# A change to a kernel

A Trainium2 kernel in raw Bass. Each change is traced through the code before it is run; then its result is given, and at the end why.

## The inputs

From the reference program:

~~~python
D_MODEL = 1024
BATCH = 1
SEQ = 256
DEPTH = 2
DEC_BATCH = 8
DEC_SEQ = 8
PAST_LEN = 2048
PAGE_SIZE = 128
BRANCH_W = D_MODEL
N_BRANCH = 3
D_FF = ((8 * D_MODEL // 3 + 127) // 128) * 128
CHUNK = 128
EPS = 1e-6
RET_HEADS = 8
RET_DK = BRANCH_W // RET_HEADS
RET_DV = BRANCH_W // RET_HEADS
RET_GN_EPS = 1e-5
ROPE_BASE = 10000.0
SSM_HEADDIM = 64
SSM_HEADS = BRANCH_W // SSM_HEADDIM
SSM_GROUPS = 2
SSM_STATE = 128
CONV_W = 4
CONV_DIM = BRANCH_W + 2 * SSM_GROUPS * SSM_STATE
RWKV_HEADDIM = 64
RWKV_HEADS = BRANCH_W // RWKV_HEADDIM
LORA_W = 64
LORA_A = 64
LORA_G = 128
RWKV_PROJ = 3 * BRANCH_W + LORA_W + LORA_A + LORA_G
RWKV_GN_EPS = 64e-5
N_MEM = 256
X_HEADS = 4
X_HEAD_DIM = D_MODEL // X_HEADS
RET_PROJ = 4 * BRANCH_W
SSM_PROJ = BRANCH_W + CONV_DIM + SSM_HEADS
GATE_PROJ = N_BRANCH * D_MODEL
PROJ = RET_PROJ + SSM_PROJ + RWKV_PROJ + GATE_PROJ
PROJ_SPLITS = [RET_PROJ, RET_PROJ + SSM_PROJ, RET_PROJ + SSM_PROJ + RWKV_PROJ]
~~~

The reference program's inputs, by name, type and shape:

~~~text
x_prompt: float32 [1, 256, 1024]
x_sample: float32 [8, 8, 1024]
mem_prompt: float32 [1, 256, 1024]
state_ret: float32 [2, 8, 8, 128, 128]
state_ssm: float32 [2, 8, 16, 64, 128]
state_conv: float32 [2, 8, 3, 1536]
state_rwkv: float32 [2, 8, 16, 64, 64]
state_shift: float32 [2, 8, 1, 3328]
cache_mem_k: float32 [2, 8, 256, 4, 256]
cache_mem_v: float32 [2, 8, 256, 4, 256]
ffa_norm: float32 [2, 1024]
ffa_w1: float32 [2, 1024, 2816]
ffa_w3: float32 [2, 1024, 2816]
ffa_w2: float32 [2, 2816, 1024]
mix_norm: float32 [2, 1024]
w_in: float32 [2, 1024, 13072]
ssm_conv_w: float32 [2, 4, 1536]
ssm_conv_b: float32 [2, 1536]
ssm_dt_bias: float32 [2, 16]
ssm_a_log: float32 [2, 16]
ssm_d: float32 [2, 16]
ssm_norm: float32 [2, 1024]
rwkv_mu: float32 [2, 3328]
rwkv_w0: float32 [2, 1024]
rwkv_w_w2: float32 [2, 64, 1024]
rwkv_a0: float32 [2, 1024]
rwkv_w_a2: float32 [2, 64, 1024]
rwkv_w_g2: float32 [2, 128, 1024]
rwkv_k_k: float32 [2, 1024]
rwkv_k_a: float32 [2, 1024]
rwkv_r_k: float32 [2, 16, 64]
rwkv_lnx_g: float32 [2, 1024]
rwkv_lnx_b: float32 [2, 1024]
w_branch: float32 [2, 3, 1024, 1024]
w_out: float32 [2, 1024, 1024]
xattn_norm: float32 [2, 1024]
mem_norm: float32 [2, 1024]
xattn_wq: float32 [2, 1024, 1024]
xattn_wk: float32 [2, 1024, 1024]
xattn_wv: float32 [2, 1024, 1024]
xattn_wo: float32 [2, 1024, 1024]
ffb_norm: float32 [2, 1024]
ffb_w1: float32 [2, 1024, 2816]
ffb_w3: float32 [2, 1024, 2816]
ffb_w2: float32 [2, 2816, 1024]
final_norm: float32 [1024]
~~~

## The kernel

This version passes the check below. Parts that the changes do not touch are left out, as marked.

~~~python
from contextlib import ExitStack, nullcontext
import math
import numpy as np
import concourse.bass as bass
from concourse import mybir
from concourse.alu_op_type import AluOpType as ALU
F32, F32R = mybir.dt.float32, mybir.dt.float32r
ACT = mybir.ActivationFunctionType
AX_X = mybir.AxisListType.X
P = 128
D = 1024
KT = D // P
L = 2
TP = 256
NS, SL = 8, 8
T = TP + NS * SL
DFF = 2816
FT = DFF // P
# ... lines 19 to 23 left out
CB = 12
# ... lines 25 to 44 left out
BASE = {}
# ... lines 46 to 62 left out
TOKQ = [0, 1, 8, 7]
# ... lines 64 to 67 left out
def constants():
# ... lines 69 to 74 left out
    pos = np.concatenate([np.arange(TP), np.tile(PAST + np.arange(SL), NS)]).astype(np.float32)
# ... lines 76 to 82 left out
    same = s // SL == t // SL
    first = -two((s // 2 == t // 2) & (s % 2 == 0) & (t % 2 == 1))
# ... lines 85 to 92 left out
    c["seqcol"] = two(np.arange(64)[:, None] // SL == np.arange(NS)[None, :])
    seqrow = (np.arange(NS)[:, None] == np.arange(64)[None, :] // SL)
    c["seqrow"] = np.tile(seqrow.reshape(1, -1), (P, 1))
    c["own4"] = i[:, None] % 32 // SL == np.arange(4)[None, :]
# ... lines 97 to 99 left out
    r[:TP:C64] = 0
    r[TP::SL] = 0
    c["reset64"] = np.tile(r, (P, 1))
    r = np.ones(T)
    r[:TP:P] = 0
    r[TP::SL] = 0
    c["reset128"] = np.tile(r, (P, 1))
    lg = np.log1p(-np.exp2(-5.0 - np.arange(8, dtype=np.float64)))
    c["kdec"] = np.exp((P - 1.0 - i)[:, None] * lg[None, :])
    c["s_kdec"] = np.exp((SL - 1.0 - i % SL)[:, None] * lg[None, :])
    c["sdec"] = np.tile(np.exp(P * lg), (P, 1))
    c["s_sdec"] = np.tile(np.exp(SL * lg), (P, 1))
    return c
def ret_constants():
# ... lines 114 to 119 left out
    ds = np.where((i >= j) & (i // SL == j // SL), np.exp(np.maximum(i - j, 0) * h), 0.0) * dk
# ... lines 121 to 147 left out
    def mark(self, ins, marks, name):
        value = marks.hit(name)
        ins.then_inc(marks.sem, 1)
        self.eng.wait_ge(marks.sem, value)
# ... lines 152 to 172 left out
def rwkv_steps(engine):
    out = []
    for c in range(NCH + 1):
        def add(name, eng):
            if eng == engine:
                out.extend((c, name, g) for g in GROUPS)
        if engine == "P":
            out.extend((c, name, g) for g in GROUPS for name in ("tokens", "products"))
        if engine == "V":
            out.extend((c, name, g) for g in GROUPS for name in ("lower", "masked"))
        add("tokens", "A")
        if c and engine == "A":
            out.extend((c - 1, "scaled", g) for g in GROUPS)
        for m in levels_of(c):
            add(("ux", m), "P")
            add(("y", m), "V")
            add(("xy", m), "P")
            add(("x", m), "V")
            if c < NCH and engine == "P" and m in RHS_AT:
                out.extend((c, name, RHS_AT.index(m)) for name in ("cross", "rhs"))
        if c == NCH:
            add("read", "P")
            add("reads", "V")
            if engine == "P":
                out.extend((c, name, g) for g in GROUPS for name in ("cross", "rhs"))
        add("g", "A")
        add("solve", "P")
        add("sa", "A")
        add("out", "P")
        if c < NCH:
            add("y", "A")
        add("done", "V")
    if engine == "V":
        out += two_ahead("only", "updated", KT)
    if engine == "P":
# ... lines 208 to 214 stand in the diff
                    (tb, "read"), (tb, "y", 2), (tb, "y", 3)]
            out += [(tb, "update")] if tb < 2 else []
            out += [(tb, "yt")]
        if engine == "V":
            out += [(tb, "tr"), (tb, "xw")] + [(tb, "score", q) for q in range(4)] + [(tb, "y")]
            out += [(tb, "state"), (tb + 1, "cumd")] if tb < 2 else []
            out += [("only", 0), ("only", 1)] if tb == 2 else []
            out += [(tb, "yf")] + (["cm"] if tb == 1 else [])
        if engine == "A":
            out += [(tb, "exp", 0), (tb, "exp", 1), (tb, "tr"), (tb, "exp", 2), (tb, "exp", 3)]
    if engine == "P":
        out += [("update", 0), "sum"] + [("update", j) for j in range(1, 4)]
    if engine == "V":
        out += ["gate", ("updated", 0), ("updated", 1), ("only", 2), ("updated", 2), ("updated", 3), ("only", 3),
                "done"] + [("updated", t) for t in range(4, NS)]
    if engine == "A":
        out += ["z", "sq", "root"]
    return out
def ret_steps(engine):
    if engine == "A":
        return ["silu"] + [("tr", tb) for tb in range(3)]
    out = ["qd"] if engine == "V" else []
    out += [("tr", tb) for tb in range(3)]
    steps = [(tb, q) for tb in range(3) for q in range(2)]
    for m in range(6):
        out += [(*steps[m], "score")]
        out += [(*steps[m - 1], "out")] if 0 < m < 5 else []
        out += ["qm"] if m == 2 and engine == "V" else []
    out += [("only", 0), ("only", 1)] if engine == "V" else []
    out += [("read", 0), ("read", 1), (2, 0, "out"), (2, 1, "out")]
    for j in range(4):
        out += [("update", j)] + ([("only", j + 2)] if engine == "V" and j < 2 else [])
    return out
UNITS = [("p", t, hd) for t in range(2) for hd in range(NX)] + [("s", b, 0) for b in SAMPLES]
def att_steps(engine):
    n, four = len(UNITS), 2 * NX + 3
    out = {"P": [("v", 0), ("v", 1), ("s", 0), ("s", 1)], "V": [("max", 0), ("max", 1), ("p", 0), ("p", 1)],
           "A": [("v", 0), ("v", 1), ("exp", 0), ("exp", 1)]}[engine]
    for u in range(n + 1):
        if engine == "P":
            out += [s for s in (("t", u), ("s", u + 2), ("o", u - 1)) if 0 <= s[1] < n]
            out += [("turn", four)] if u == four + 2 else []
        if engine == "V":
# ... lines 258 to 262 left out
        if engine == "A":
            out += [("t", u)] if u < n else []
            out += [("exp", u + 2)] if u + 2 < n else []
    out += {"P": [("turn", n - 1)], "V": [("ot", n - 1), ("o", n - 1)], "A": []}[engine]
    return out
def build(nc, ins, outs):
    with ExitStack() as ctx:
        def sem(name):
            return ctx.enter_context(nc.semaphore(name))
# ... lines 272 to 286 left out
        gp = ctx.enter_context(nc.psum_tensor("gemm_banks", [P, RING, 512], F32))
        mp = ctx.enter_context(nc.psum_tensor("mixer_banks", [P, 4, 512], F32))
        def bank(k):
            return mp[:, k, :] if k < 4 else gp[:, k - 4, :]
# ... lines 291 to 293 left out
        def sum_spans():
            return [mp[:].rearrange("p a b -> p (a b)"), gp[:, 0, :]]
        class Region:
            def __init__(self, at=0, end=AW):
                self.at, self.end = at, end
            def __call__(self, *dims):
# ... lines 300 to 303 left out
                return split(v, *dims)
        def split(v, *dims):
            if len(dims) < 2:
                return v
            names = "abcdef"[:len(dims)]
            return v.rearrange(f"p ({' '.join(names)}) -> p {' '.join(names)}", **dict(zip(names, dims)))
        def K(name, lo=0, hi=P):
            a, n = CONST[name]
            return const[lo:hi, a:a + n]
        def PR(name, i=0, parts=P):
            a, _ = PF[name]
            if isinstance(i, int):
                return par[0:parts, a + i:a + i + 1]
            return par[0:parts, bass.ds(i + a, 1)]
        def rep(v, n):
            return v.unsqueeze(1).to_broadcast([v.shape[0], n, v.shape[1]])
        def head_rows(hh):
            return slice(64 * hh, 64 * hh + 64)
        def each(v, n):
            return v.unsqueeze(len(v.shape)).to_broadcast([*v.shape, n])
# ... lines 324 to 342 left out
        gates = [split(arena[:, gates_at + j * KT * T:gates_at + (j + 1) * KT * T], KT, T) for j in (1, 2, 0)]
# ... lines 344 to 376 left out
        XX, KR = R(2, 2, 4, C64), R(KT, 2, C64)
# ... lines 378 to 401 left out
        dts = R(10, T)
        rb = split(flat(dts)[:, 0:KT * T], KT, T)
        tok = R(3, 4, 16)
# ... lines 405 to 413 left out
        dg = R(NS + 2, 16)
# ... lines 415 to 417 left out
        cumd = split(spare[:, 0:16 * P], 16, P)
        edge, edge_part, new_s, new_p = (split(spare[:, a:a + n * CB], CB, *d) for a, n, d in (
            (16 * P, 24, (NS, 3)), (16 * P + 24 * CB, 16, (NS, 2)), (16 * P + 40 * CB, 24, (NS, 3)), (16 * P + 64 * CB, 3, (3,))))
        one_cum = dts[0:48, 4]
        R = Region(AW - KT * T - CB * (NS + 1) * 3, AW - KT * T)
        conv_s = R(CB, NS, 3)
# ... lines 424 to 440 left out
        chunk_done, psum_free = sem("chunk_done"), sem("psum_free")
# ... lines 442 to 447 left out
        rw_saved = sem("rw_saved")
# ... lines 449 to 453 left out
        def arrived(eng, layer, name, count=None):
            s, whole = dma[name]
            eng.wait_ge(s, layer * whole + (whole if count is None else 16 * count))
            eng.sem_inc(waits_taken, 1)
# ... lines 458 to 476 left out
        rw = {e: marks(f"rwkv_{n}", rwkv_steps(e)) for e, n in (("P", "products"), ("V", "vector"), ("A", "copies"))}
# ... lines 478 to 484 left out
        ss = {e: marks(f"ssd_{n}", ssd_steps(e)) for e, n in (("P", "products"), ("V", "vector"), ("A", "scalar"))}
        rt = {e: marks(f"ret_{n}", ret_steps(e)) for e, n in (("P", "products"), ("V", "vector"), ("A", "scalar"))}
        gate_open = marks("gate_sigmoids", [0, 1, 2])
        at = {e: marks(f"att_{n}", att_steps(e)) for e, n in (("P", "products"), ("V", "vector"), ("A", "scalar"))}
        layer_sems = ([chunk_done, psum_free, weights_high, weights_split, high_used, gated, acts_high, acts_low, squared, own_act, own_dve] + w_here + [blocks_zeroed, rw_saved] + fill_stored
# ... lines 490 to 574 left out
        def _(pool):
# ... lines 576 to 578 left out
            def weights(i, unit, pos):
# ... lines 580 to 582 left out
                nc.gpsimd.tensor_tensor(w_low[:, slot], ring[:, pos % RING, 0:D], w_high[:, slot].bitcast(F32),
                                        ALU.subtract).then_inc(weights_split, 1)
# ... lines 585 to 590 left out
            with pool.Fori(0, L) as l:
# ... lines 592 to 602 left out
                pool.dma_start(conv_s, ins["conv"][l]).then_inc(dma["conv_here"][0], 16)
# ... lines 604 to 610 left out
                        pool.wait_ge(rw["V"].sem, rw["V"].value[(c, "done", g)])
                    for b in (2 * c, 2 * c + 1):
                        pool.dma_start(sample_state(b), ins["rwkv"][l, b]).then_inc(dma["rwkv_states_here"][0], 16)
                pool.wait_ge(rw["A"].sem, rw["A"].value[(NCH - 1, "scaled", GROUPS[-1])])
                n += save(outs["p_rwkv"][l], S)
                fill("fill_rwkv", PREP_FILLS + AHEAD, 19)
                pool.wait_ge(rw["V"].sem, rw["V"].value[("updated", KT - 1)])
# ... lines 618 to 622 left out
                pool.sem_inc(rw_saved, 1)
# ... lines 624 to 631 left out
                pool.wait_ge(cv_first.sem, cv_first.value[CB - 1])
# ... lines 633 to 637 left out
                pool.wait_ge(ss["V"].sem, ss["V"].value[(1, "state")])
                n += save(outs["p_ssm"][l], sst)
                for t, b in enumerate(IN_PAIRS):
                    if t == NS // 2:
                        pool.wait_ge(ss["V"].sem, ss["V"].value["done"])
                        pool.dma_start(outs["ssd"], rb).then_inc(dma["ssd_stored"][0], 16)
                    pool.wait_ge(ss["V"].sem, ss["V"].value[("updated", t)])
# ... lines 645 to 652 left out
                pool.wait_ge(rt["V"].sem, rt["V"].value[(1, 1, "out")])
# ... lines 654 to 663 left out
                    pool.wait_ge(rt["V"].sem, rt["V"].value[("update", j)])
# ... lines 665 to 687 left out
                pool.wait_ge(at["P"].sem, at["P"].value[("v", 1)])
# ... lines 689 to 694 left out
                    pool.wait_ge(at["P"].sem, at["P"].value[("s", 2 * NX + b - 6)])
                    load_k(b)
                for b in (5, 6, 7):
                    pool.wait_ge(at["P"].sem, at["P"].value[("o", 2 * NX + b - 5)])
# ... lines 699 to 706 left out
        def _(pe):
# ... lines 708 to 787 left out
            def second_ff(seg):
                b, g0 = BASE[seg], gate_base[seg]
                for c in range(FT):
                    pe.wait_ge(weights_high, RANK[b] + c + 1)
                    slot = (RANK[b] + c) % AHEAD
                    here = [(j, *divmod(c * KT + j, FT)) for j in range(KT)]
# ... lines 794 to 812 left out
            def need(m, name):
                pe.wait_ge(m.sem, m.value[name])
# ... lines 815 to 988 left out
            def ssd():
# ... lines 990 to 1006 left out
                def cum(tb, q):
# ... lines 1008 to 1013 left out
                    here = bank(4 + q % 2)[0:n, :].rearrange("p (a b) -> p a b", b=P)[:, :, 0:n]
# ... lines 1015 to 1256 left out
                for name, u in att_steps("P"):
# ... lines 1258 to 1262 left out
            mm(mp[:, 0, 0:T], K("ones"), nsq[:, 1], start=False, stop=True).then_inc(layer_sums, 1)
# ... lines 1264 to 1293 left out
        def _(act_):
            A_ = Engine(act_, own_act)
            f = nc.scalar.activation
            def need(m, name):
                act_.wait_ge(m.sem, m.value[name])
# ... lines 1299 to 1301 left out
            def weights(i, unit, pos):
                s, slot = pos % RING, RANK[pos] % AHEAD
                act_.wait_ge(w_here[s], i * (16 * unit // RING) + 16 * (pos // RING + 1))
                if RANK[pos] >= AHEAD:
                    act_.wait_ge(high_used, i * unit + (RANK[pos] - AHEAD + 1))
                f(w_high[:, slot], ring[:, s, 0:D], ACT.Copy).then_inc(weights_high, 1)
# ... lines 1308 to 1312 left out
            def high_parts(tag, src, full=None):
                if tag != "ffa":
                    act_.wait_ge(chunk_done, BASE[PAIRS[tag]])
# ... lines 1316 to 1320 left out
            def norm(tag):
                nc.scalar.preload_act_table_set("natural_log_exp_and_others")
                if tag == "ffa":
                    act_.wait_ge(layer_sums, layer + 1)
# ... lines 1325 to 1327 left out
            def square(seg, sq, i, evacuations):
                act_.wait_ge(psum_free, RING + BASE[seg] + evacuations)
# ... lines 1330 to 1334 left out
            def silus(seg):
                b, g0 = BASE[seg], gate_base[seg]
                def silu(i, c):
                    act_.wait_ge(chunk_done, i * RING + (b + c + 1))
# ... lines 1339 to 1341 left out
                    act_.wait_ge(psum_free, i * RING + (RING + b + c + 2))
                    f(act_high[:, i * 2 + c // 2, :], act[:, i * 2 + c // 2, :], ACT.Copy).then_inc(acts_high, 1)
# ... lines 1344 to 1349 left out
                act_.wait_ge(gated, g0 + FT)
# ... lines 1351 to 1360 left out
            def fill(seg, count):
                for c in range(filled[seg], filled[seg] + count):
                    i, pos = FILLS[seg] + c, BASE[seg] + c
                    act_.wait_ge(chunk_done, pos + 1)
                    if i >= STAGES:
                        act_.wait_ge(fill_stored[i % STAGES], 16 * (i // STAGES))
                    f(stage[:, i % STAGES], fill_bank(seg, c), ACT.Copy).then_inc(psum_free, 1)
                    weights(0, RING, pos + AHEAD)
                filled[seg] += count
            def rwkv_columns():
                b = BASE["rwkv"]
                nc.scalar.preload_act_table_set("sigmoid_and_others")
                def gates(i):
                    need(lora_mm, i)
                    A_(f(LW[:, i], bank(0)[:, 0:T], ACT.Sigmoid, bias=PR("w0", i)))
                    A_(f(Aa[:, i], bank(1)[:, 0:T], ACT.Sigmoid, bias=PR("a0", i)))
                    A_(f(rw_g[:, i], bank(2)[:, 0:T], ACT.Copy))
                    A_.mark(f(gain[:, i], Aa[:, i], ACT.Identity, bias=one_less[:, i:i + 1], scale=PR("k_a", i)), lora_act, i)
                def keys(i):
                    act_.wait_ge(psum_free, RING + b + 3 + i)
                    A_(f(Bt[:, i], kk_[:, i], ACT.Copy, scale=PR("k_k", i)))
                    square = f(E3[:, i], kk_[:, i], ACT.Square, scale=PR("k_k", i))
                    A_.mark(square, pre_a, ("squares", i // 4)) if i % 4 == 3 else A_(square)
                for c in range(RT):
                    if c == 2:
                        act_.wait_ge(psum_free, RING + b + 2)
# ... lines 1387 to 1393 left out
                    if c == 16:
                        nc.scalar.preload_act_table_set("exp_and_others")
                        need(pre_v, "c")
                        A_.mark(f(E, LW, ACT.Exp, scale=-math.exp(-0.5)), pre_a, "e")
                    if c == 17:
                        A_.mark(f(LW, LW, ACT.Exp, scale=math.exp(-0.5)), pre_a, "e3")
                        nc.scalar.preload_act_table_set("natural_log")
                    if c == 19:
                        need(pre_v, ("kkmax", 1))
                        A_(f(E3, E3, ACT.Ln, scale=float(1 << 20)))
                    if c == 20:
                        nc.scalar.preload_act_table_set("exp_and_others")
                        A_.mark(f(E3, E3, ACT.Exp, bias=K("eps")[:, 3:4], scale=-0.5), pre_a, "norms")
# ... lines 1407 to 1409 left out
            def gate_copy(c):
                act_.wait_ge(chunk_done, BASE["gates"] + c + 1)
                if c == 6:
                    need(rt["V"], ("only", 3))
                f(gates[0][:, c], gate_bank(c), ACT.Copy).then_inc(psum_free, 1)
            def rw_headnorm(sq, root, eps):
# ... lines 1416 to 1421 left out
                A_(f(r0_, b0, ACT.Ln, bias=eps, scale=1.0 / hsize["rw"]))
                A_(f(r1_, b1, ACT.Ln, bias=eps, scale=1.0 / hsize["rw"]))
                A_(f(b0, r0_, ACT.Exp, scale=-0.5))
                A_.mark(f(b1, r1_, ACT.Exp, scale=-0.5), hn_a, ("rw", "root"))
                fill("fill_rwkv", 3)
            def ret_headnorm(sq, root, eps):
# ... lines 1428 to 1438 left out
                A_(f(r1_, b1, ACT.Ln, bias=eps, scale=1.0 / hsize["ret"]))
                A_.mark(f(r0_, b0, ACT.Ln, bias=eps, scale=1.0 / hsize["ret"]), hn_a, ("ret", "logs"))
                A_.mark(f(root, root, ACT.Exp, scale=-0.5), hn_a, ("ret", "root"))
# ... lines 1442 to 1447 left out
            def rwkv():
                fill("fill_rwkv", PREP_FILLS - 4)
                need(pre_v, "done")
                act_.wait_ge(blocks_zeroed, 1)
                V, A, M = rw["V"], rw["A"], rw["P"]
                for c in range(NCH + 1):
# ... lines 1454 to 1458 left out
                    for g in GROUPS:
# ... lines 1460 to 1462 left out
                        f(Vc[:, gs], vt, ACT.Copy)
                        if c < NCH:
                            f(Ktok[:, gs], kt, ACT.Copy)
                            need(V, (c, "lower", g))
                            A_.mark(f(Btok[:, gs], bt, ACT.Copy, scale=-1.0), A, (c, "tokens", g))
                        else:
                            f(Ktokbd[0:64, gs, 64:128], kt[0:64], ACT.Copy)
                            f(Ktokbd[64:128, gs, 0:64], kt[64:128], ACT.Copy)
                            need(V, (c, "lower", g))
                            f(Btokbd[0:64, gs, 0:64], bt[0:64], ACT.Copy, scale=-1.0)
                            A_.mark(f(Btokbd[64:128, gs, 64:128], bt[64:128], ACT.Copy, scale=-1.0), A, (c, "tokens", g))
                    for g in GROUPS if c else ():
                        need(V, (c - 1, "done", g))
                        for p in range(4 * g, 4 * g + 4):
                            ins_ = f(S[:, p], S[:, p], ACT.Copy, scale=pend[:, p, c - 1:c])
                        A_.mark(ins_, A, (c - 1, "scaled", g))
                    for g in GROUPS:
                        need(M, (c, "rhs", g))
                        A_.mark(f(Gc[:, 4 * g:4 * g + 4], four(g, 0, 256), ACT.Copy), A, (c, "g", g))
                    for g in GROUPS:
                        need(M, (c, "solve", g))
                        A_.mark(f(SAc[:, 4 * g:4 * g + 4], four(g, 2, 0), ACT.Copy), A, (c, "sa", g))
                    for g in GROUPS if c < NCH else ():
                        need(M, (c, "out", g))
                        A_.mark(f(Bt[:, 4 * g:4 * g + 4, tc], four(g, 1, 256), ACT.Copy), A, (c, "y", g))
                rw_headnorm(E, E3, K("eps")[:, 2:3])
            def ssm_columns():
                V, A = ss["V"], ss["A"]
                b = BASE["ssm"]
                silus_at = {4: (0,), 5: (1, 2), 6: (3,), **{c: (c - 2,) for c in range(7, 13)}, 13: (11,)}
                silus_at[6] = (3, 4)
                silus_at[7] = (5,)
# ... lines 1495 to 1500 stand in the diff
                        need(cv_v, i)
                        A_.mark(f(xc[:, i], filtered[:, i % 4], ACT.Silu), cv_a, i)
                for c in range(1 + CB):
                    if AHEAD <= c < 1 + CB - AHEAD:
                        weights(0, RING, b + c + AHEAD)
# ... lines 1506 to 1512 stand in the diff
                            act_.wait_ge(cv_a.sem, cv_a.value[i - 4])
                        A_(f(new_p[:, i], here[:, TP - 3:TP], ACT.Copy))
                        A_(f(new_s[:, i], in_samples(here)[:, :, SL - 3:SL], ACT.Copy))
                        A_.mark(f(filtered[:, i % 4], here[:, 0:T], ACT.Identity, bias=PR("conv_b", i), scale=PR("conv_w", 3 * CB + i)),
# ... lines 1517 to 1530 stand in the diff
                act_.wait_ge(psum_free, evacuated["ssm"])
                silus(1 + CB)
                nc.scalar.preload_act_table_set("exp_and_others")
            def ssd():
                V, A, M = ss["V"], ss["A"], ss["P"]
                need(cv_v, CB - 1)
                A_.mark(f(cumd[32:48], each(K("ident", 32, 48)[:, 32:48], P), ACT.Copy, scale=-1.0), A, "negated")
                fill("fill_ssd", 1)
                for tb, (c0, n) in enumerate(TBS):
                    fill("fill_ssd", 1)
                    for q in range(4):
                        if q == 2:
                            need(V, (tb, "tr"))
                            A_.mark(f(btok[0:n], bank(2)[0:n, 0:2 * P].rearrange("p (a b) -> p a b", b=P), ACT.Copy), A, (tb, "tr"))
                        need(M, (tb, "cum", q))
                        if q >= 2:
                            need(V, (tb, "score", q - 2))
                        here, s = bank(4 + q % 2)[0:n, :].rearrange("p (a b) -> p a b", b=P)[:, :, 0:n], seg[0:n, q % 2, :, 0:n]
                        A_(f(s, here, ACT.Relu, scale=-1.0))
                        A_.mark(f(s, s, ACT.Exp, scale=-1.0), A, (tb, "exp", q))
                        if q % 2:
                            fill("fill_ssd", 1)
                    if tb == 2:
                        arrived(act_, layer, "z_back")
# ... lines 1555 to 1562 left out
            def retention():
                V, A, M = rt["V"], rt["A"], rt["P"]
                arrived(act_, layer, "vg_back")
                act_.wait_ge(psum_free, evacuated["ret"])
                A_.mark(f(qkvg[:, 24:32], qkvg[:, 24:32], ACT.Silu), A, "silu")
                for tb, (c0, n) in enumerate(TBS):
                    need(M, ("tr", tb))
                    A_(f(vtk[0:n, tb, 0:512], bank(6)[0:n, 0:512], ACT.Copy))
                    A_.mark(f(vtk[0:n, tb, 512:1024], bank(7)[0:n, 0:512], ACT.Copy), A, ("tr", tb))
# ... lines 1572 to 1574 left out
            def attention():
                V, A, M = at["V"], at["A"], at["P"]
                for name, u in att_steps("A"):
                    if name == "v":
                        need(M, ("v", u))
                        A_(f(vtok[:, u, 0:512], bank(0)[:, 0:512], ACT.Copy))
                        A_.mark(f(vtok[:, u, 512:1024], bank(1)[:, 0:512], ACT.Copy), A, ("v", u))
                    if name == "exp":
# ... lines 1583 to 1585 left out
                        A_.mark(f(prob[:, u % 2], bank(u % 2)[:, 0:NMEM], ACT.Exp, bias=amax[:, u:u + 1], scale=XSCALE,
                                  accum_out=asum[:, u:u + 1]), A, ("exp", u))
                    if name == "t":
# ... lines 1589 to 1591 left out
                        A_.mark(f(probT[:, u % 2], bank(2 + u % 2)[:, 0:2 * P].rearrange("p (a b) -> p a b", b=P), ACT.Copy),
                                A, ("t", u))
            act_.wait_ge(x_here, 32)
            for part in PARTS:
                f(nsq[:, 2 * part:2 * part + 2], x[:, 2 * part:2 * part + 2], ACT.Square).then_inc(first_squares, 1)
            with act_.Fori(0, L) as layer:
# ... lines 1598 to 1614 left out
                arrived(act_, layer, "ssd_back")
                high_parts("ssd", rb_back)
                arrived(act_, layer, "gates_back")
# ... lines 1618 to 1620 left out
                arrived(act_, layer, "mem_here")
# ... lines 1622 to 1624 left out
                act_.wait_ge(psum_free, evacuated["rwkv_out"])
                high_parts("out", merged)
                need(n_sum, "mem")
                rsqrt(mroot, mp[:, 1, 0:NMEM], minv, n_root, "mem")
# ... lines 1629 to 1632 left out
                rsqrt(xroot, mp[:, 0, 0:T], xinv, n_root, "xattn")
# ... lines 1634 to 1639 left out
                arrived(act_, layer, "stored", SAVES)
# ... lines 1641 to 1644 left out
                act_.wait_ge(psum_free, evacuated["ffb2"])
                layer_end(act_, layer)
                A_.n = 0
            act_.wait_ge(layer_sums, L + 1)
            f(nroot, mp[:, 0, 0:T], ACT.Ln, bias=K("eps")[:, 0:1], scale=1.0 / D).then_inc(final_root, 1)
            act_.wait_ge(final_root, 1)
            f(ninv, nroot, ACT.Exp, scale=-0.5).then_inc(final_inv, 1)
        @block.vector
        def _(dve):
            V_ = Engine(dve, own_dve)
            tt, ts, stt = nc.vector.tensor_tensor, nc.vector.tensor_scalar, nc.vector.scalar_tensor_tensor
            copy = nc.vector.tensor_copy
            def need(m, name):
                dve.wait_ge(m.sem, m.value[name])
            def scale_all(dst, src, gain, inv, marked=None, m=None):
                for k in range(KT):
                    ins_ = stt(dst[:, k, :], src[:, k, :], PR(gain, k), inv, ALU.mult, ALU.mult)
# ... lines 1662 to 1666 left out
            def weights(i, unit, pos):
# ... lines 1668 to 1670 left out
                tt(w_low[:, slot], ring[:, pos % RING, 0:D], w_high[:, slot].bitcast(F32), ALU.subtract).then_inc(weights_split, 1)
# ... lines 1672 to 1702 left out
            def gated_product(seg):
                b, g0 = BASE[seg], gate_base[seg]
                def product(i, c):
# ... lines 1706 to 1713 left out
                    tt(act_low[:, i * 2 + c // 2, :], a, act_high[:, i * 2 + c // 2, :].bitcast(F32), ALU.subtract).then_inc(acts_low, 1)
# ... lines 1715 to 1793 left out
            def prepare_rwkv(c):
# ... lines 1795 to 1811 left out
                if c == 22:
                    for i in range(KT):
                        ins_ = stt(E3[:, i], rr[:, i], PR("r_k", i), kk_[:, i], ALU.mult, ALU.mult)
                        V_(ins_) if i < KT - 1 else V_.mark(ins_, pre_v, "rk")
                if c == 23:
                    ar0, kkc, ec = AR[:, :, 0:NCH, 0], chunks64(Bt[:, :, 0:TP]), chunks64(E[:, :, 0:TP])
                    V_(tt(ar0[:, :, :, 1:C64], kkc[:, :, :, 1:C64], ec[:, :, :, 0:C64 - 1], ALU.mult))
                    V_(copy(ar0[:, :, :, 0], kkc[:, :, :, 0]))
                    V_(copy(pend, ec[:, :, :, C64 - 1]))
                if c == 24:
                    ar0 = AR[:, :, NCH, 0].rearrange("p a (b t) -> p a b t", t=SL)
                    kkc, ec = (v[:, :, TP:T].rearrange("p a (b t) -> p a b t", t=SL) for v in (Bt, E))
                    V_(tt(ar0[:, :, :, 1:SL], kkc[:, :, :, 1:SL], ec[:, :, :, 0:SL - 1], ALU.mult))
                    V_(copy(ar0[:, :, :, 0], kkc[:, :, :, 0]))
                    V_(copy(pends, ec[:, :, :, SL - 1]))
                    V_(tt(kk_, kk_, LW, ALU.mult))
                if c == RT - 1:
# ... lines 1829 to 1832 left out
                    arrived(dve, layer, "x_stored")
                    arrived(dve, layer, "shift_stored")
            def strided(v, *dims, skip=0):
                return bass.AP(tensor=v.tensor, offset=v.offset + skip, ap=[list(v.ap[0])] + [list(d) for d in dims])
            def halves(name):
                return split(K(name), 2, C64).unsqueeze(1).to_broadcast([P, 4, 2, C64])
            def rwkv():
                V, A, M = rw["V"], rw["A"], rw["P"]
                V_.mark(nc.vector.memset(S, 0.0), pre_v, "done")
                for i in range(KT):
                    V_(stt(rr[:, i], rr[:, i], PR("lnx_b", i), rw_g[:, i], ALU.add, ALU.mult))
                for i in range(KT):
                    V_(ts(rw_g[:, i], rw_g[:, i], PR("lnx_g", i), None, ALU.mult))
                V_(nc.vector.memset(Ys, 0.0))
                dve.wait_ge(blocks_zeroed, 1)
                for c in range(NCH + 1):
# ... lines 1849 to 1853 left out
                    def start_l(g):
                        need(M, (c, "tokens", g))
                        V_(tt(Lc[:, 4 * g:4 * g + 4], bv(g, 2, 0), rep(K(pre + "lo"), 4), ALU.mult))
                        V_.mark(tt(XX[:, g, 1], bv(g, 2, 0), rep(K("nm0t"), 4), ALU.mult), V, (c, "lower", g))
                    def start_x(g):
                        need(M, (c, "products", g))
                        xr = strided(XX[:, g, 0, 0], (C64, 4), (RBc[:, 4 * g].offset - XX[:, g, 0, 0].offset, 2), (1, C64))
                        V_(tt(xr, split(bank(4 * g)[:, 0:512], 4, 2, C64), halves(pre + "xr"), ALU.mult))
                        x8 = XX[:, g].rearrange("p a b c -> p (a b) c")
                        V_.mark(tt(x8, x8, rep(K("ident2"), 8), ALU.add), V, (c, "masked", g))
                    def mask_kr(g):
                        V_(tt(KR[:, 4 * g:4 * g + 4], split(bank(4 * g + 1)[:, 0:512], 4, 2, C64), halves(pre + "kr"), ALU.mult))
# ... lines 1866 to 1871 left out
                    def x(m, g):
# ... lines 1873 to 1875 left out
                        old, more = (strided(v, *parts, skip=b) for v in (XX[:, g, 0, 0], bank(4 * g + 2)))
                        V_.mark(tt(old, old, more, ALU.add), V, (c, ("x", m), g))
# ... lines 1878 to 1887 left out
                    if c == NCH:
                        for g in GROUPS:
                            need(M, (c, "read", g))
                            rd = bv(g, 2, 0, 128)
                            V_(copy(GSc[:, 4 * g:4 * g + 4], rd[:, :, 0:64]))
                            V_.mark(copy(YS[:, 4 * g:4 * g + 4], rd[:, :, 64:128]), V, (c, "reads", g))
# ... lines 1894 to 1900 left out
                def only(p):
                    if p >= 2:
                        need(M, ("update", p - 2))
                    V_(tt(Vx[:, p % 2], rep(Vc[:, p], NS), each(K("seqcol"), C64), ALU.mult))
                    V_.mark(tt(SAx[:, p % 2], rep(SAc[:, p], NS), each(K("seqcol"), C64), ALU.mult), V, ("only", p))
# ... lines 1906 to 1909 left out
                for p in range(KT):
# ... lines 1911 to 1913 left out
                    V_.mark(tt(sp_, sp_, each(pends[:, p], C64), ALU.mult), V, ("updated", p))
                    if p + 2 < KT:
                        only(p + 2)
                need(hn_a, ("rw", "sq"))
                V_(tt(LW, Bt, rw_g, ALU.mult))
                need(hn_a, ("rw", "root"))
                (b0, b1), (v0, v1) = sum_spans(), spans(LW)
                V_.mark(tt(v1, b1, v1, ALU.mult), hn_v, ("rw", "tail"))
                V_(tt(v0, b0, v0, ALU.mult))
                V_.mark(tt(rc, LW, rr, ALU.add), hn_v, ("rw", "done"))
            def convolve(i):
                need(cv_first, i)
                here, d, w = gp[:, (BASE["ssm"] + 1 + i) % RING], filtered[:, i % 4], lambda s: PR("conv_w", (3 - s) * CB + i)
                here_s, d_s = in_samples(here), in_samples(d)
                V_(stt(d_s[:, :, 0:3], here_s[:, :, 0:3], w(0), edge[:, i], ALU.mult, ALU.add))
                for s in (1, 2, 3):
                    V_(stt(d_s[:, :, s:SL], here_s[:, :, 0:SL - s], w(s), d_s[:, :, s:SL], ALU.mult, ALU.add))
                for s in (1, 2):
                    V_(stt(d[:, s:TP], here[:, 0:TP - s], w(s), d[:, s:TP], ALU.mult, ALU.add))
                V_.mark(stt(d[:, 3:TP], here[:, 0:TP - 3], w(3), d[:, 3:TP], ALU.mult, ALU.add), cv_v, i)
# ... lines 1934 to 1985 stand in the diff
                V, A, M = ss["V"], ss["A"], ss["P"]
                D_ = lambda k: dts[0:16, k]
                id16 = K("ident", 0, 16)[:, 0:16]
                def spread(tb):
                    c0, n = TBS[tb]
                    if tb:
                        need(M, (tb - 1, "cum", 3))
                    V_.mark(tt(cumd[0:16, :, 0:n], rep(D_(0)[:, c0:c0 + n], 16), each(id16, n), ALU.mult), V, (tb, "cumd"))
                def only(j):
                    if j >= 2:
                        need(M, ("update", j - 2))
                    V_.mark(ts(bm[0:64, j % 2], btok[0:64], K("own4", 0, 64)[:, j:j + 1], None, ALU.mult), V, ("only", j))
                def decayed(t):
                    s3 = split(ssS[:, IN_PAIRS[t]], 16, C64)
                    V_(tt(s3, s3, each(elast[:, 2 + IN_PAIRS[t]], C64), ALU.mult))
                def updated(t):
                    need(M, ("update", t // 2))
                    s2 = split(ssS[:, IN_PAIRS[t]], 2, 512)
                    added = (gp[:, 0:2, :], mp[:, 0:2, :], mp[:, 2:4, :])[t % 3]
                    V_.mark(tt(s2, s2, added, ALU.add), V, ("updated", t))
                need(M, "tok")
                V_(copy(tok[:, 0:2, 1:4], bank(0)[:, 0:128].rearrange("p (a b c) -> p a b c", b=4, c=16)[:, :, 1:4]))
                V_(copy(tok[0:64, 2, 1:4], bank(0)[0:64, 128:192].rearrange("p (b c) -> p b c", c=16)[:, 1:4]))
                V_.mark(copy(elast, bank(1)[:, 0:(NS + 2) * 16].rearrange("p (a b) -> p a b", b=16)), V, "tok")
                spread(0)
                V_(nc.vector.memset(sst, 0.0))
                for tb, (c0, n) in enumerate(TBS):
                    need(M, (tb, "tr"))
                    heads8 = lambda v: v.rearrange("p (a b) -> p a b", b=C64)
                    for g in range(2):
                        V_(tt(heads8(xdt[0:n, g * 512:(g + 1) * 512]), heads8(bank(g)[0:n, 0:512]),
                              each(tok[0:n, tb, 1, 8 * g:8 * g + 8], C64), ALU.mult))
                    V_.mark(tt(cbm[0:n, :, 0:n], bank(2)[0:n, 2 * P:4 * P].rearrange("p (a b) -> p a b", b=P)[:, :, 0:n],
                               rep(K("ssdmask", 0, n) if tb < 2 else K("s_ssdmask", 0, 64), 2), ALU.mult), V, (tb, "tr"))
                    for g in range(2):
                        ins_ = tt(heads8(xw[0:n, g * 512:(g + 1) * 512]), heads8(bank(g)[0:n, 0:512]),
                                  each(tok[0:n, tb, 3, 8 * g:8 * g + 8], C64), ALU.mult)
                        V_(ins_) if g == 0 else V_.mark(ins_, V, (tb, "xw"))
                    for q in range(4):
# ... lines 2025 to 2027 left out
                        V_.mark(tt(sco[0:n, q % 2, :, 0:n], seg[0:n, q % 2, :, 0:n], rep(cbm[0:n, q // 2, 0:n], 4), ALU.mult),
                                V, (tb, "score", q))
                    y3 = split(ytok, 16, C64)[0:n]
                    need(M, (tb, "read"))
                    for g in range(2):
                        V_(tt(y3[:, 8 * g:8 * g + 8], heads8(bank(g)[0:n, 0:512]), each(tok[0:n, tb, 2, 8 * g:8 * g + 8], C64),
# ... lines 2034 to 2039 left out
                    if tb < 2:
                        need(M, (tb, "update"))
                        s3 = split(sst, 16, C64)
                        V_(tt(s3, s3, each(elast[:, tb], C64), ALU.mult))
                        V_.mark(tt(split(sst, 2, 512), split(sst, 2, 512), gp[:, 0:2, :], ALU.add), V, (tb, "state"))
# ... lines 2045 to 2050 left out
                    for k in range(8):
                        xk = xc[:, k, c0:c0 + n]
                        ins_ = stt(xk, xk, PR("ssm_d", k), bank((3, 6)[k // 4])[:, (k % 4) * P:(k % 4) * P + n], ALU.mult, ALU.add)
                        V_(ins_) if k < 7 else V_.mark(ins_, V, (tb, "yf"))
                    if tb == 1:
                        for g in range(2):
                            ins_ = tt(Cm[:, g], rep(xc[:, 10 + g, TP:T], NS), split(K("seqrow"), NS, C64), ALU.mult)
# ... lines 2058 to 2074 left out
            def retention():
                V, A, M = rt["V"], rt["A"], rt["P"]
                arrived(dve, layer, "rettab_here")
                V_(tt(qd[:, :, 0:P], qkvg[:, 0:8, P:TP], qtab, ALU.mult))
                for b in SAMPLES:
                    ins_ = tt(qd[:, :, P + b * SL:P + (b + 1) * SL], qkvg[:, 0:8, TP + b * SL:TP + (b + 1) * SL],
                              qtab[:, :, 0:SL], ALU.mult)
                    V_(ins_) if b < NS - 1 else V_.mark(ins_, V, "qd")
                for tb, (c0, n) in enumerate(TBS):
                    need(M, ("tr", tb))
                    kd = K("kdec" if tb < 2 else "s_kdec", 0, n)
                    for g in range(2):
                        ins_ = tt(split(ktok[:, tb], 8, P)[0:n, 4 * g:4 * g + 4],
                                  bank(4 + g)[0:n, :].rearrange("p (a b) -> p a b", b=P), each(kd[:, 4 * g:4 * g + 4], P), ALU.mult)
# ... lines 2089 to 2099 left out
                def out(m):
# ... lines 2101 to 2104 left out
                    o = copy(ra[:, hs, c0:c0 + n], bank(2 + m % 2)[:, 0:4 * n].rearrange("p (a b) -> p a b", b=n))
# ... lines 2106 to 2110 left out
                    if tb == 0:
                        V_.mark(copy(Sp[:, hs], st), V, (tb, q, "out"))
                    else:
                        V_(tt(Sp[:, hs], Sp[:, hs], each(K("sdec")[:, hs], P), ALU.mult))
# ... lines 2115 to 2182 left out
                for name, u in att_steps("V"):
# ... lines 2184 to 2209 left out
            for part in range(1, 4):
                dve.wait_ge(first_squares, part + 1)
                ins_ = tt(nsq[:, 0:2], nsq[:, 0:2], nsq[:, 2 * part:2 * part + 2], ALU.add)
                ins_.then_inc(first_added, 1)
                dve.wait_ge(first_added, part)
# ... lines 2215 to 2349 left out
~~~

## The check

Each version is built for the chip and then run in the instruction-level simulator with its race detector on. The run must end, and the outputs must be finite and agree with the reference within bounds. A version can fail by a data race, a semaphore race, a deadlock, NaN or inf, wrong values, a read of memory that it has not written, or a refusal by the build. The simulator fills memory that was never written with NaN and refuses most reads of bytes that still belong to an earlier tile.

## Change 1, to the kernel above

~~~diff
--- before.py
+++ after.py
@@ -208,7 +208,7 @@
         out += [("update", p) for p in range(KT)]
     return out
 def ssd_steps(engine):
-    out = {"P": ["tok"], "V": ["x", "u", "dt", "small", "tok", (0, "cumd")], "A": ["e", "ln", "exps", "negated"]}[engine]
+    out = {"P": ["tok"], "V": ["edges", "x", "u", "dt", "small", "tok", (0, "cumd")], "A": ["edges", "e", "ln", "exps", "negated"]}[engine]
     for tb in range(3):
         if engine == "P":
             out += [(tb, "tr"), (tb, "cum", 0), (tb, "cum", 1), (tb, "y", 0), (tb, "cum", 2), (tb, "y", 1), (tb, "cum", 3),
@@ -1495,6 +1495,8 @@
                 for c in range(AHEAD):
                     weights(0, RING, b + AHEAD + c)
                 need(hn_v, ("rw", "done"))
+                arrived(act_, layer, "conv_here")
+                A_.mark(f(mp[:, 0, 0:CB * NS * 3], conv_s.rearrange("p a b c -> p (a b c)"), ACT.Copy), ss["A"], "edges")
                 act_.wait_ge(rw_saved, 1)
                 def silus(c):
                     for i in silus_at.get(c, ()):
@@ -1506,7 +1508,7 @@
                     act_.wait_ge(chunk_done, b + c + 1)
                     here = gp[:, (b + c) % RING]
                     if c == 0:
-                        f(dts[0:16, 1], here[0:16, 0:T], ACT.Identity, bias=PR("dt_bias", 0, 16)).then_inc(psum_free, 1)
+                        f(mp[0:16, 0, 0:T], here[0:16, 0:T], ACT.Identity, bias=PR("dt_bias", 0, 16)).then_inc(psum_free, 1)
                     else:
                         i = c - 1
                         if i >= 4:
@@ -1517,14 +1519,15 @@
                                 cv_first, i)
                     if c == 1:
                         need(V, "x")
-                        f(dts[0:16, 4], dts[0:16, 3], ACT.Exp, scale=-1.0)
+                        f(mp[0:16, 1, 0:T], mp[0:16, 2, 0:T], ACT.Exp, scale=-1.0)
                         A_.mark(f(dts[0:16, 9, 0:1], PR("a_log", 0, 16), ACT.Exp), A, "e")
                     if c == 2:
                         need(V, "u")
-                        A_.mark(f(dts[0:16, 6], dts[0:16, 5], ACT.Ln), A, "ln")
+                        A_.mark(f(dts[0:16, 6], mp[0:16, 2, 0:T], ACT.Ln), A, "ln")
                     if c == 6:
                         need(V, "dt")
-                        f(dts[0:16, TOKQ[3]], dts[0:16, TOKQ[3]], ACT.Exp)
+                        f(mp[0:16, 2, 0:T], dts[0:16, TOKQ[3]], ACT.Exp)
+                        f(mp[0:16, 3, 0:T], dts[0:16, TOKQ[0]], ACT.Exp)
                         A_.mark(f(dts[0:16, TOKQ[2]], dts[0:16, TOKQ[0]], ACT.Exp), A, "exps")
                     silus(c)
                 first_weights("fill_ssd")
@@ -1934,52 +1937,57 @@
                 dve.sem_inc(psum_free, 1)
             def edges():
                 w = lambda j, n: each(each(par[:, PF["conv_w"][0] + j * CB:PF["conv_w"][0] + (j + 1) * CB], NS), n)
-                V_(tt(edge, conv_s, w(0, 3), ALU.mult))
-                V_(tt(edge_part, conv_s[:, :, :, 1:3], w(1, 2), ALU.mult))
-                V_(tt(edge[:, :, :, 0:2], edge[:, :, :, 0:2], edge_part, ALU.add))
-                V_(tt(edge_part[:, :, :, 0:1], conv_s[:, :, :, 2:3], w(2, 1), ALU.mult))
-                V_(tt(edge[:, :, :, 0:1], edge[:, :, :, 0:1], edge_part[:, :, :, 0:1], ALU.add))
+                old, acc = (split(mp[:, k, 0:CB * NS * 3], CB, NS, 3) for k in (0, 1))
+                part = split(mp[:, 2, 0:CB * NS * 2], CB, NS, 2)
+                need(ss["A"], "edges")
+                V_(tt(acc, old, w(0, 3), ALU.mult))
+                V_(tt(part, old[:, :, :, 1:3], w(1, 2), ALU.mult))
+                V_(tt(acc[:, :, :, 0:2], acc[:, :, :, 0:2], part, ALU.add))
+                V_(tt(part[:, :, :, 0:1], old[:, :, :, 2:3], w(2, 1), ALU.mult))
+                V_(tt(acc[:, :, :, 0:1], acc[:, :, :, 0:1], part[:, :, :, 0:1], ALU.add))
                 bias = par[:, PF["conv_b"][0]:PF["conv_b"][0] + CB]
-                V_(tt(edge, edge, each(each(bias, NS), 3), ALU.add))
+                dve.wait_ge(rw_saved, 1)
+                V_.mark(tt(edge, acc, each(each(bias, NS), 3), ALU.add), ss["V"], "edges")
+                V_(nc.vector.memset(one_cum, 0.0))
+                V_(nc.vector.memset(one_cum[0:16], 1.0))
             def ssm_columns():
                 V, A = ss["V"], ss["A"]
                 D_ = lambda k: dts[0:16, k]
                 V_.restart()
-                arrived(dve, layer, "conv_here")
-                dve.wait_ge(rw_saved, 1)
                 edges()
                 dve.wait_ge(psum_free, RING + BASE["ssm"] + 1)
-                V_(ts(D_(2), D_(1), 0.0, None, ALU.max))
-                V_(ts(D_(3), D_(1), -1.0, None, ALU.mult))
-                V_.mark(tt(D_(3), D_(3), D_(1), ALU.max), V, "x")
+                x_, u_, v_, w_ = (mp[0:16, k, 0:T] for k in range(4))
+                V_(ts(w_, x_, 0.0, None, ALU.max))
+                V_(ts(v_, x_, -1.0, None, ALU.mult))
+                V_.mark(tt(v_, v_, x_, ALU.max), V, "x")
                 convolve(0)
                 need(A, "e")
-                V_.mark(ts(D_(5), D_(4), 1.0, None, ALU.add), V, "u")
+                V_.mark(ts(v_, u_, 1.0, None, ALU.add), V, "u")
                 convolve(1)
                 need(A, "ln")
-                V_(ts(D_(5), D_(5), 1.0, 1e-30, ALU.subtract, ALU.add))
-                V_(nc.vector.reciprocal(D_(5), D_(5)))
-                V_(stt(D_(6), D_(6), 1e-30, D_(5), ALU.add, ALU.mult))
-                V_(tt(D_(6), D_(6), D_(4), ALU.mult))
+                V_(ts(v_, v_, 1.0, 1e-30, ALU.subtract, ALU.add))
+                V_(nc.vector.reciprocal(v_, v_))
+                V_(stt(v_, D_(6), 1e-30, v_, ALU.add, ALU.mult))
+                V_(tt(v_, v_, u_, ALU.mult))
                 convolve(2)
-                V_(tt(D_(1), D_(6), D_(2), ALU.add))
-                V_(ts(D_(2), D_(1), dts[0:16, 9, 0:1], -1.0, ALU.mult, ALU.mult))
-                V_(nc.vector.tensor_tensor_scan(D_(0), K("reset128", 0, 16), D_(2), 0.0, ALU.mult, ALU.add))
-                cp, lp = (D_(k)[:, 0:TP].rearrange("p (c t) -> p c t", t=P) for k in (0, 7))
-                cs, ls = (D_(k)[:, TP:T].rearrange("p (c t) -> p c t", t=SL) for k in (0, 7))
+                V_(tt(x_, v_, w_, ALU.add))
+                V_(copy(D_(1), x_))
+                V_(ts(w_, x_, dts[0:16, 9, 0:1], -1.0, ALU.mult, ALU.mult))
+                V_(nc.vector.tensor_tensor_scan(u_, K("reset128", 0, 16), w_, 0.0, ALU.mult, ALU.add))
+                V_(copy(D_(0), u_))
+                cp, lp = (v[:, 0:TP].rearrange("p (c t) -> p c t", t=P) for v in (u_, D_(7)))
+                cs, ls = (v[:, TP:T].rearrange("p (c t) -> p c t", t=SL) for v in (u_, D_(7)))
                 V_(tt(lp, each(cp[:, :, P - 1], P), cp, ALU.subtract))
                 V_.mark(tt(ls, each(cs[:, :, SL - 1], SL), cs, ALU.subtract), V, "dt")
-                V_(nc.vector.memset(one_cum, 0.0))
-                V_(nc.vector.memset(one_cum[0:16], 1.0))
-                V_(copy(one_cum[32:48], D_(0)))
+                V_(copy(one_cum[32:48], u_))
                 convolve(3)
                 convolve(4)
                 convolve(5)
                 need(A, "exps")
-                V_(tt(D_(7), D_(7), D_(1), ALU.mult))
+                V_(tt(D_(7), v_, D_(1), ALU.mult))
                 id16 = K("ident", 0, 16)[:, 0:16]
-                V_(tt(dg[0:16, 0:2], each(D_(8)[:, P - 1:TP:P], 16), rep(id16, 2), ALU.mult))
-                V_.mark(tt(dg[0:16, 2:], each(D_(8)[:, TP + SL - 1:T:SL], 16), rep(id16, NS), ALU.mult), V, "small")
+                V_(tt(dg[0:16, 0:2], each(w_[:, P - 1:TP:P], 16), rep(id16, 2), ALU.mult))
+                V_.mark(tt(dg[0:16, 2:], each(w_[:, TP + SL - 1:T:SL], 16), rep(id16, NS), ALU.mult), V, "small")
                 for i in range(6, CB):
                     convolve(i)
             def ssd():
~~~

### Trace

1. Hunks in order.
 - Step lists: "edges" becomes the first mark for V and for A in `ssd_steps`.
 - ACT prologue: waits `conv_here`, then copies conv_s into mixer bank 0, columns 0:288, marked A "edges", before the `rw_saved` wait.
 - ACT c == 0: dt_bias output moves from dts[0:16, 1] to mp[0:16, 0, 0:320].
 - ACT c == 1, 2, 6: inputs and outputs move to banks 1, 2 and 3.
 - DVE `edges()`: old is bank 0, acc bank 1, part bank 2; the `rw_saved` wait moves after the arithmetic; V "edges" is marked; the `one_cum` memsets move here.
 - DVE `ssm_columns`: x_, u_, v_, w_ are banks 0, 1, 2, 3; the `conv_here` wait leaves DVE.

2. Sizes. CB * NS * 3 = 12 * 8 * 3 = 288 fp32, part is 192, and T = 256 + 64 = 320. All fit the 512 fp32 of one bank. ACT and DVE write 4-byte elements, which PSUM accepts from both. Size and write dtype close.

3. Is bank 0 free when ACT copies conv_s there? The head norm used `sum_spans()`, which is all of mp plus gp bank 0. DVE reads b1 in the "tail" instruction and b0 in the next one, then marks ("rw", "done"). ACT issues the copy after `need(hn_v, ("rw", "done"))`. DVE's old reads precede it, and ACT's own root writes precede those. PE's use of mp in this span is in left-out lines. On the printed lines this closes.

4. conv_s arrival. `arrived(act_, layer, "conv_here")` stands directly before the copy, and the matching DVE call is gone, so `waits_taken` still receives one increment for it. DVE no longer reads conv_s: it reads bank 0 after `need(ss["A"], "edges")`. Closed by that need.

5. Mark counts. V hits "edges", "x", "u", "dt", "small" in the listed order; A hits "edges", "e", "ln", "exps", then "negated" in `ssd`. The lists and the code agree, so the values are not shifted.

6. Can the moved waits close a cycle? ACT marks "edges" before waiting on `rw_saved`. DVE waits for A "edges", then for `rw_saved`, which Pool raises after its saves. The visible Pool wait there is rw V ("updated", KT - 1), earlier on DVE. No cycle is visible.

7. Bank 0, second writer. ACT's queue runs: copy of conv_s with A "edges"; `act_.wait_ge(rw_saved, 1)`; for c = 0 no weights call if AHEAD is above 0; `act_.wait_ge(chunk_done, b + c + 1)`; then `f(mp[0:16, 0, 0:T], here[0:16, 0:T], ACT.Identity, ...)`. DVE, after A "edges", reads bank 0 three times: `tt(acc, old, w(0, 3))`, the read of `old[:, :, :, 1:3]`, and the read of `old[:, :, :, 2:3]`. Partitions 0:16, columns 0:288 are common to both. What holds ACT back until the third read is complete?

8. Candidates for that order.
 - `rw_saved`: Pool increments it, and DVE takes its own wait on it only after the three reads. The Pool wait shown needs only the earlier ("updated", KT - 1). The increment may therefore come before, during or after the reads.
 - `chunk_done` b + 1: raised for the first ssm chunk by PE. That chunk needs split weights and a free ring bank, and nothing printed makes it depend on `edges()`. DVE raises nothing between A "edges" and its V "edges" mark other than its own-engine progress.
 - V "edges": it is marked after the final tt into edge, and it is the natural order here. The whole c == 0 path on ACT has no `need(V, "edges")`; the first V wait on ACT is `need(V, "x")` at c == 1, after the write.
 No candidate orders the pair.

9. Consequence. If the chunk is ready and the saves are done early, ACT overwrites rows 0:16 of old with x while DVE still reads it. It is a write after read on the same bytes, and also two engines in bank 0, quadrant 0, which the Trainium skill's PSUM page says the hardware neither arbitrates nor stalls. The next dependency, `psum_free` RING + BASE + 1, protects DVE's read of x but not ACT's write.

10. Later reuse of the banks. u_ is written by ACT at c == 1 after V "x", after all acc reads. The "u" and "ln" handoffs alternate between DVE and ACT. At c == 6 ACT writes bank 2 and bank 3 after V "dt"; DVE's last reads of v_ and w_ before that are the x_ sum and the scan, both before "dt". DVE reads them again after A "exps". After "dt", DVE reads u_ in bank 1 while ACT touches banks 2 and 3. ACT's Ln reads v_ after "u", and DVE rewrites v_ only after "ln". These close.

11. Does anything lose its input? `dts[0:16, TOKQ[0]]` is D_(0), copied from u_. D_(1) is copied from x_, and D_(7) is written by lp and ls. The Exp into bank 3 feeds dg where D_(8) did, and D_(8) itself is still written by the "exps" instruction. one_cum is dts[0:48, 4]; its memsets follow the `rw_saved` wait, and no one now writes D_(4) on rows 0:16. Values are supplied.

12. Operand legality. `tt(acc[:, :, :, 0:2], acc[:, :, :, 0:2], part, ALU.add)` takes both inputs from PSUM; so do `tt(v_, v_, x_, ALU.max)`, `tt(v_, v_, u_, ALU.mult)`, `tt(x_, v_, w_, ALU.add)` and the lp subtraction. The Trainium skill's PSUM page allows VectorE one tensor input from PSUM and says a second is read as zeros with no error reported. On the chip this gives wrong numbers. A refusal by the builder is possible, but no printed line shows such a check.

13. Weighing. There are two faults: the unordered overwrite of bank 0 at c == 0, and the two-PSUM-input instructions. The second would come first only if the build rejects it, and otherwise shows as values at the end. The first is met in layer 0 before any output is compared, and a detector that goes by ordering sees it whatever the timing. The forecast is a data race on mixer bank 0, with a build refusal as the nearest alternative.

Verdict before the run: it fails with a data race (chance of passing: 6 in 100).

### Result

The version was refused by the build.

~~~text
AssertionError: tensor_tensor: in0 and in1 cannot both be in PSUM; an instruction reads at most one non-scalar input from PSUM (copy one to SBUF first)
  line 1655, in build: @block.vector
  line 2240, in _: ssm_columns()
  line 1957, in ssm_columns: edges()
  line 1945, in edges: V_(tt(acc[:, :, :, 0:2], acc[:, :, :, 0:2], part, ALU.add))
~~~

## Trying a fix

Step 12 found it: line 1945 adds `part` (bank 2) to `acc` (bank 1), and the message allows one PSUM input. The second add, max, products and `lp`/`ls` repeat it. Each needs an SBUF operand; `conv_s` is spent once copied. Step 9's race needs `need(V, "edges")`.

~~~diff
--- before.py
+++ after.py
@@ -1509,4 +1509,5 @@
                     here = gp[:, (b + c) % RING]
                     if c == 0:
+                        need(V, "edges")
                         f(mp[0:16, 0, 0:T], here[0:16, 0:T], ACT.Identity, bias=PR("dt_bias", 0, 16)).then_inc(psum_free, 1)
                     else:
@@ -1938,5 +1939,5 @@
             def edges():
                 w = lambda j, n: each(each(par[:, PF["conv_w"][0] + j * CB:PF["conv_w"][0] + (j + 1) * CB], NS), n)
-                old, acc = (split(mp[:, k, 0:CB * NS * 3], CB, NS, 3) for k in (0, 1))
+                old, acc = split(mp[:, 0, 0:CB * NS * 3], CB, NS, 3), conv_s
                 part = split(mp[:, 2, 0:CB * NS * 2], CB, NS, 2)
                 need(ss["A"], "edges")
@@ -1959,6 +1960,6 @@
                 x_, u_, v_, w_ = (mp[0:16, k, 0:T] for k in range(4))
                 V_(ts(w_, x_, 0.0, None, ALU.max))
-                V_(ts(v_, x_, -1.0, None, ALU.mult))
-                V_.mark(tt(v_, v_, x_, ALU.max), V, "x")
+                V_(ts(D_(3), x_, -1.0, None, ALU.mult))
+                V_.mark(tt(v_, D_(3), x_, ALU.max), V, "x")
                 convolve(0)
                 need(A, "e")
@@ -1968,14 +1969,14 @@
                 V_(ts(v_, v_, 1.0, 1e-30, ALU.subtract, ALU.add))
                 V_(nc.vector.reciprocal(v_, v_))
-                V_(stt(v_, D_(6), 1e-30, v_, ALU.add, ALU.mult))
-                V_(tt(v_, v_, u_, ALU.mult))
+                V_(stt(D_(6), D_(6), 1e-30, v_, ALU.add, ALU.mult))
+                V_(tt(D_(6), D_(6), u_, ALU.mult))
                 convolve(2)
-                V_(tt(x_, v_, w_, ALU.add))
+                V_(tt(x_, D_(6), w_, ALU.add))
                 V_(copy(D_(1), x_))
                 V_(ts(w_, x_, dts[0:16, 9, 0:1], -1.0, ALU.mult, ALU.mult))
                 V_(nc.vector.tensor_tensor_scan(u_, K("reset128", 0, 16), w_, 0.0, ALU.mult, ALU.add))
                 V_(copy(D_(0), u_))
-                cp, lp = (v[:, 0:TP].rearrange("p (c t) -> p c t", t=P) for v in (u_, D_(7)))
-                cs, ls = (v[:, TP:T].rearrange("p (c t) -> p c t", t=SL) for v in (u_, D_(7)))
+                cp, lp = (v[:, 0:TP].rearrange("p (c t) -> p c t", t=P) for v in (D_(0), D_(7)))
+                cs, ls = (v[:, TP:T].rearrange("p (c t) -> p c t", t=SL) for v in (D_(0), D_(7)))
                 V_(tt(lp, each(cp[:, :, P - 1], P), cp, ALU.subtract))
                 V_.mark(tt(ls, each(cs[:, :, SL - 1], SL), cs, ALU.subtract), V, "dt")
~~~

Every printed two-tensor instruction of the change then has at most one PSUM input. The V "edges" wait orders the bank 0 overwrite and closes no visible cycle, since ACT already waits for `rw_saved`. `conv_s` is written only after A "edges"; `D_(3)` and `D_(6)` only after `rw_saved`. The remaining risk is left-out code: a PE user of the mixer banks in this span, or another owner of the `conv_s` bytes. Chance of passing: 77 in 100.

The patched version passed the check.

The run confirms that the build accepts every operand and that the simulated outputs agree; the patched version was not run on a chip. The patch cures the refusal. "products" is loose: one is a product, the other the sum `tt(x_, v_, w_, ALU.add)`. That "`conv_s` is spent" partly guesses at left-out lines. `need(V, "edges")`, untested alone, gives up ACT's overlap with `edges()`; bank 1, now free there, could hold x if u took bank 0, which was not tried. Some scratch returns to SBUF.

## Why change 1 failed

The deciding rule is VectorE's limit of one tensor input from PSUM, given by the Trainium skill's PSUM page and enforced here by the builder. Before the change nothing in these lines could break it: `conv_s`, `edge` and `edge_part` lay in SBUF, and so did every `D_(k)` row of `dts`. The products with `w(...)` stay legal because `w` is a view of `par`.

On a chip. The build refuses this version, so no program exists and nothing reaches a chip.

The trace in hindsight. Step 13 went wrong. It ranked the bank 0 overwrite first because it is "met in layer 0 before any output is compared". That ordering compares two events of a run, whereas an operand's memory is known when the instruction is built, before any run. Step 12 treated a refusal as only possible because "no printed line shows such a check"; the check printed above lists a refusal by the build among its failures, and both inputs were plainly views of `mp`.

Step 12's list was also incomplete: it omitted the second `acc` plus `part` sum and the `ls` subtraction, so seven instructions break the rule.

The overwrite of bank 0 in steps 7 to 9 was never run with the operands mended and the order missing, so no result shows it as a race. The patched version waits for V "edges" before that write, which orders it after the three reads.

To carry over. When a change moves VectorE scratch from SBUF to PSUM, list both tensor inputs of every VectorE instruction that uses it and look for pairs that both lie in PSUM. Rank such a pair ahead of any race, since the builder can judge it before anything runs.
